# A change to a kernel

A Trainium2 kernel in raw Bass. Each change is traced through the code before it is run; then its result is given, and at the end why.

## The inputs

From the reference program:

~~~python
D_MODEL = 2048
BATCH = 1
SEQ = 256
DEPTH = 2
GRID_W = 64
HEAD_DIM = 128
A_HEADS = 8
A_KV_HEADS = 2
B_HEADS = 4
B_Q_LORA = 512
B_KV_LORA = 256
B_NOPE = 128
B_ROPE = 64
B_V = 128
C_HEADS = 4
WIN_ROWS = 8
WIN_COLS = 16
D_MIX = A_HEADS * HEAD_DIM + B_HEADS * B_V + C_HEADS * HEAD_DIM
Q_BLOCK = 128
ROPE_THETA = 10000.0
NORM_EPS = 1e-6
IN_SPLITS = (
    A_HEADS * HEAD_DIM,
    A_KV_HEADS * HEAD_DIM,
    A_KV_HEADS * HEAD_DIM,
    A_HEADS * HEAD_DIM,
    B_Q_LORA,
    B_KV_LORA,
    B_ROPE,
    B_HEADS * B_V,
    C_HEADS * HEAD_DIM,
    C_HEADS * HEAD_DIM,
    C_HEADS * HEAD_DIM,
    C_HEADS * HEAD_DIM,
)
D_IN = sum(IN_SPLITS)
DEPTH_2 = 1
MIX_WIDTH = D_MODEL
NSA_HEAD_DIM = 64
NSA_HEADS = (MIX_WIDTH // 2) // NSA_HEAD_DIM
NSA_KV_HEADS = max(1, NSA_HEADS // 4)
NSA_GROUP = NSA_HEADS // NSA_KV_HEADS
NSA_WIDTH = NSA_HEADS * NSA_HEAD_DIM
NSA_KV_WIDTH = NSA_KV_HEADS * NSA_HEAD_DIM
CMP_LEN = 32
CMP_STRIDE = 16
CMP_HIDDEN = 128
EPS = 1e-6
def setup_inputs(seed=0):
    out = dict(first_inputs(seed))
    for name, value in second_inputs(seed + 1).items():
        if name != "x":
            out[name + "_2"] = value
    return out
def setup_inputs(seed=0):
    import zlib
    import numpy as np
    out = dict(_drawn_inputs(seed))
    spreads = {}
    factors = {'b_q_norm': 2.673,
     'b_ada_2': 7.85,
     'g_norm_mix_2': 8.0,
     'g_norm_ffn_2': 26.553,
     'g_norm_final_2': 8.058,
     'cmp_pe_k_2': 8.0,
     'cmp_pe_v_2': 43.693,
     'cmp_k_w1_2': 3.299,
     'cmp_k_w2_2': 3.147,
     'g_nsa_out_2': 64.0,
     'g_ret_out_2': 8.0,
     'peer_u_2': 2.669}
    for name, (base, spread) in spreads.items():
        noise = np.random.default_rng([zlib.crc32(name.encode()), seed]).standard_normal(out[name].shape)
        drawn = base * np.exp(spread * noise) if base else spread * noise
        out[name] = __import__('jax').numpy.asarray(drawn.astype(out[name].dtype))
    for name, factor in factors.items():
        out[name] = (out[name] * factor).astype(out[name].dtype)
    return out
~~~

## The kernel

This version passes the check below. Parts that the changes do not touch are left out, as marked.

~~~python
from contextlib import ExitStack
import numpy as np
import concourse.bass as bass
from concourse import mybir
P = 128
F32 = mybir.dt.float32
F32R = mybir.dt.float32r
F16 = mybir.dt.float16
U32 = mybir.dt.uint32
ALU = mybir.AluOpType
ACT = mybir.ActivationFunctionType
AX = mybir.AxisListType.X
SEQ, DM = 256, 2048
T = SEQ // P
KD = DM // P
LAYERS = 2
HD = 128
# ... lines 18 to 20 left out
NSA_HEADS, NSA_D = 16, 64
CMP_LEN, CMP_STRIDE = 32, 16
NCMP = (SEQ - CMP_LEN) // CMP_STRIDE + 1
RET_HEADS = 8
PEER_HEADS, KEYS, TOPK = 8, 128, 16
PAIRS = PEER_HEADS * TOPK
MODS = 6
R = 4
UNIT = 2048
TM_G, FM_G, LAT_G, WO_G = 6, 6, 1, 4
LAYER_G = TM_G + FM_G + LAT_G + WO_G
# ... lines 32 to 39 left out
PART = KEYS // PARTS
PART_G = PART // R
EXPERT_ORDER = ("U0", "U1", "V0", "U2", "V1", "U3", "V2", "V3")
G_OF = {name: G_EXP + i * PART_G for i, name in enumerate(EXPERT_ORDER)}
# ... lines 44 to 47 left out
BATCH = 8
# ... lines 49 to 62 left out
A_Q, A_K, A_V, B_CQ, C_V, B_CKV, B_KR, TM_W = 0, 1024, 1280, 1536, 2048, 2560, 2816, 3072
# ... lines 64 to 66 left out
T_BANKS = (4, 5, 6, 7, 2, 3, 4, 5)
TM2_BANKS = (4, 5, 6, 2, 4, 5, 6, 2)
WQ_BANKS = (4, 5, 6, 7, 0, 1, 2, 3)
EARLY = (8, 13)
TM_END = B_KR + 64 - (TM_G - 1) * 512
GATE_CHUNKS = 16
C_Q, C_K, FM_C = 16, 20, 24
# ... lines 74 to 119 left out
        self.eng, self.sem, self.base, self.n = eng, sem, 0, 0
# ... lines 121 to 130 left out
ACTS = WL + 2 * UNIT
# ... lines 132 to 134 left out
def block(nc, stream, ada, cond, small, const1, const2, decays, keys, nbr_bias, g_post, g_final, x, out):
    ctx = ExitStack()
    def sb(name, shape, dt=F32):
        return ctx.enter_context(nc.sbuf_tensor(name, shape, dt))
    def sem(name):
        return ctx.enter_context(nc.semaphore(name))
    with ctx:
        X = sb("X", [P, T, DM])
# ... lines 143 to 147 left out
        gsc = sb("gsc", [P, 2, KD])
# ... lines 149 to 169 left out
        ps = ctx.enter_context(nc.psum_tensor("ps", [P, 8, 512], F32))
        def area(at, *dims, buf=BIG):
            n = int(np.prod(dims))
            v = buf[:, at:at + n]
            if len(dims) == 1:
                return v
            names = "abcd"[:len(dims)]
            spec = "p (" + " ".join(names) + ") -> p " + " ".join(names)
            return v.rearrange(spec, **dict(zip(names, dims)))
# ... lines 179 to 181 left out
        ident, one, power = small_of("ident"), small_of("one"), small_of("pow")
        g_pre = small_of("g_pre", 4, KD)
        g_cq, g_ckv = small_of("b_qn", 2, 4), small_of("b_kvn", 2, 2)
        Xn = area(ACTS, T, DM)
# ... lines 186 to 188 left out
        PT = area(ACTS, T, TM_W)
        PF = area(ACTS + 6144, FM_C, SEQ)
        OT = PF[:, 0:KD, :]
        ROT, C1 = ACTS + 12288, ACTS + 14848
# ... lines 193 to 198 stand in the diff
        qn_heads, qp_heads = [q.rearrange("p t (h q) -> p t h q", h=2) for q in (qnT, qpT)]
        knT, kpT = area(WL + 2048, 4, SEQ), area(WL + 3072, SEQ)
        prob = [area(HH + 1024 * i, 2, T, SEQ) for i in range(2)]
# ... lines 202 to 259 left out
        ss2, rstd2 = stat[:, 0:2], stat[:, 2:4]
# ... lines 261 to 278 left out
        unit_done = sem("unit_done")
# ... lines 280 to 282 left out
        x_load = [sem(f"x_load{j}") for j in range(3)]
# ... lines 284 to 286 left out
        x_done, xb_done, xg_done, grow_done = sem("x_done"), sem("xb_done"), sem("xg_done"), sem("grow_done")
        gg_done, xg_sum = sem("gg_done"), sem("xg_sum")
        ysq_done, ylast_sq, yg_done = sem("ysq_done"), sem("ylast_sq"), sem("yg_done")
        tm_free, fm_free = sem("tm_free"), sem("fm_free")
        half_done, shaped, act_passed = sem("half_done"), sem("shaped"), sem("act_passed")
        sq_done, prs_done, xn_done = sem("sq_done"), sem("prs_done"), sem("xn_done")
        ht_full, ht_act, ht_dve = sem("ht_full"), sem("ht_act"), sem("ht_dve")
        mod_sum, mod_done = sem("mod_sum"), sem("mod_done")
        dve_step, pool_step = sem("dve_step"), sem("pool_step")
# ... lines 296 to 298 left out
        qpt_full, qpt_done = sem("qpt_full"), sem("qpt_done")
        s_full, nb_done, exp_done, p_ready = sem("s_full"), sem("nb_done"), sem("exp_done"), sem("p_ready")
# ... lines 301 to 306 stand in the diff
        gsc_done, kz_done, cin_done = sem("gsc_done"), sem("kz_done"), sem("cin_done")
        hid_done, kc_full, kc_done = sem("hid_done"), sem("kc_full"), sem("kc_done")
# ... lines 309 to 334 left out
        TM_N = TM_G + WO_G
# ... lines 336 to 339 left out
        N_U = N_WQ + WQ_G * R
# ... lines 341 to 343 left out
        def _(sp):
            sp.dma_start(ring[:, 0, :], stream[0]).then_inc(w_ready[0], 16)
            sp.dma_start(SM[:, :], small).then_inc(small_ready, 16)
            sp.dma_start(X[:, 0, :], x[0, 0:P, :]).then_inc(x_load[0], 16)
            for half in range(2):
                cols = slice(half * (DM // 2), (half + 1) * (DM // 2))
                sp.dma_start(X[:, 1, cols], x[0, P:2 * P, cols]).then_inc(x_load[1 + half], 16)
# ... lines 351 to 359 left out
            for g in (G_CMP + 1, G_CMP + 2):
                for s in range(R):
                    if s < 2:
                        sp.wait_ge(lo_done, g * R + (s + 1 - R))
                    else:
                        sp.wait_ge(unit_done, g * R + (s + 1 - R))
# ... lines 366 to 376 left out
            sp.wait_ge(unit_done, G_OF["V3"] * R)
            sp.dma_start(gfin, g_final).then_inc(gfin_ready, 16)
            for j in range(4):
# ... lines 380 to 382 left out
                sp.dma_start(out[0, t * P:(t + 1) * P, cols], X[:, t, cols]).then_inc(out_done, 16)
            sp.wait_ge(out_done, 16 * 4)
        @blk.tensor
        def _(pe):
            mm = pe.matmul
            def unit(g, s):
                pe.wait_ge(w_ready[s], 16 * (g + 1))
            def settle():
                pe.sem_inc(pe_passed, 1)
            def keep_awake(n, bank):
                for _ in range(n):
                    mm(ps[:, bank, 0:P], ident, ident, start=True, stop=True)
# ... lines 395 to 410 left out
            def rows_group(g, n, pair, cols=512, use=None, layer=None, after_first=None, place=(0, 1, 2, 3), begun=0, rest=(), between=None):
                if not begun:
                    pe.wait_ge(tm_free, n + 1)
                for s in range(R):
                    if s == 1:
                        for norm, part in rest:
                            transposed(norm, part)
                    if between is not None and s:
                        between(s)
                    if s or not begun:
                        if use is not None:
                            operand_part(use, s)
                        if layer is not None:
                            norm_part(layer, s)
                        split(g, s)
                    rows_slice(g, s, pair, cols, place, 0 if s else begun, 24).then_inc(unit_done, 1)
                    if after_first is not None and s == 0:
                        after_first()
            def up(g, c, n, use=None, halves=None, free=1):
                pe.wait_ge(fm_free, n + free)
# ... lines 431 to 445 left out
                for k in range(KD):
# ... lines 447 to 449 left out
                    last = mm(ps[:, 4 + c, 0:SEQ], wl[:, c % 2, k * P:(k + 1) * P], hh[:, k, :], start=False,
                              stop=(k == KD - 1), skip_group_check=True)
                last.then_inc(unit_done, 1)
            def prenorm(i, banks):
                for b in range(8):
                    if b % 2 == 0:
                        pe.wait_ge(xn_done, i * 8 + (b + 2))
                    for kk in range(2):
                        k = 2 * b + kk
                        for t in range(T):
                            last = pe.transpose(ps[:, banks[b], kk * SEQ + t * P:kk * SEQ + (t + 1) * P],
                                                Xn[:, t, k * P:(k + 1) * P], ident)
                    last.then_inc(ht_full, 1)
            def transposed(i, part, banks=T_BANKS):
                pe.wait_ge(xn_done, i * 8 + 2 * (part + 1))
                for b in (2 * part, 2 * part + 1):
                    for kk in range(2):
# ... lines 467 to 481 stand in the diff
                        up(l * LAYER_G + i + TM_G, c, l * FM_C + i * R + c)
                pe.wait_ge(qk_ready, 2 * (l + 1))
                for b in range(5):
                    if b == 4:
                        pe.wait_ge(fm_free, (l + 1) * FM_C + R)
                    for half in range(2):
                        for t in range(T):
                            at = (2 * b + half) * HD
                            last = pe.transpose(ps[:, b, half * SEQ + t * P:half * SEQ + (t + 1) * P],
                                                PT[:, t, at:at + HD], ident)
# ... lines 492 to 500 left out
                def scores(j):
                    i, pair = j // 2, 2 * (j % 2)
# ... lines 503 to 527 left out
                last.then_inc(unit_done, 1)
# ... lines 529 to 533 left out
                last.then_inc(unit_done, 1)
# ... lines 535 to 545 left out
                last.then_inc(unit_done, 1)
# ... lines 547 to 554 left out
                last.then_inc(unit_done, 1)
# ... lines 556 to 565 left out
                for j in range(ROUNDS):
                    i, pair, buf = j // 2, 2 * (j % 2), j % 2
# ... lines 568 to 574 left out
                    if j == ROUNDS - 2:
                        pe.wait_ge(tm_free, l * TM_N + (TM_G + 1))
# ... lines 577 to 584 left out
                            pe.wait_ge(qpt_done, l + 1)
                            settle()
                        scores(j + 2)
# ... lines 588 to 593 stand in the diff
                    for hh2 in range(2):
                        h = pair + hh2
                        for kt in range(T):
                            v = (PT[:, kt, A_V + i * HD:A_V + (i + 1) * HD] if i < 2 else
                                 vB[:, kt, h * HD:(h + 1) * HD] if i == 2 else
                                 PT[:, kt, C_V + h * HD:C_V + (h + 1) * HD])
                            last = mm(ps[:, 6 + buf, hh2 * SEQ:(hh2 + 1) * SEQ], v, probT[buf][:, hh2, kt, :],
                                      start=(kt == 0), stop=(kt == 1))
# ... lines 602 to 608 stand in the diff
                for k in range(4 * part, 4 * part + 4):
                    for t in range(T):
                        last = mm(ps[:, 3 + 4 * t, 0:NGATE], hT[:, k, t * P:(t + 1) * P],
                                  c2("w_gate", KD, NGATE)[:, k, :], start=(k == 0), stop=(k == KD - 1))
                if part == 3:
                    last.then_inc(gates_full, 1)
            def between_first(s):
                if s < 3:
                    transposed(LAYERS, s + 1, TM2_BANKS)
                gates(s)
            transposed(LAYERS, 0, TM2_BANKS)
            transposed(LAYERS, 1, TM2_BANKS)
            pe.wait_ge(c2_ready, 16)
            gates(0)
            for i in range(TM2_G):
                if i == 1:
                    pe.wait_ge(gw_done, 1)
                rows_group(G_TM2 + i, N_TM2 + i, i % 2, use=None if i else LAYERS, between=None if i else between_first)
            def compress(w):
                pe.wait_ge(cin_done, w + 1)
                for u in range(2):
                    unit(G_CMP + w, 2 + u)
                    for j in range(16):
                        last = mm(ps[:, w, 0:4 * NCMP], ring[:, 2 + u, j * P:(j + 1) * P],
                                  cmp_in[w][:, :, 16 * u + j, :], start=(u == 0 and j == 0), stop=(u == 1 and j == 15))
                    last.then_inc(unit_done, 1)
            def compressed_keys():
                pe.wait_ge(hid_done, 1)
                mm(ps[:, 2, 0:4 * NCMP], c2("w2k"), hid[:, 0:4 * NCMP], start=True, stop=True).then_inc(kc_full, 1)
# ... lines 638 to 711 left out
            pe.wait_ge(fm_free, N_WQ + R - 1)
            for i in range(8):
# ... lines 714 to 734 left out
                else:
                    pe.wait_ge(fm_free, N_WQ + R)
# ... lines 737 to 752 left out
            def nsa_rows(c):
                for t in range(T):
                    src = onsa[:, t * NSA_HEADS + 2 * c:t * NSA_HEADS + 2 * c + 2, :].rearrange("p a b -> p (a b)")
# ... lines 756 to 855 left out
            def down_last(g):
                split(g, R - 1)
                b = (R - 1) % 2
                for n, (t, d) in enumerate(BANK_ORDER):
# ... lines 860 to 863 left out
                    last.then_inc(y_ready if n < 7 else unit_done, 1)
# ... lines 865 to 881 left out
            def down_half_last(g, c, p):
                split(g, c)
                for t in range(T):
# ... lines 885 to 891 left out
                    last.then_inc(unit_done if t else half_ready, 1)
            def down_half_unit(g, c, p, first, free=None):
                split(g, c)
                for i2 in range(2):
                    for t in range(T):
                        if t and not i2 and free is not None:
                            pe.wait_ge(fm_free, free)
# ... lines 899 to 904 left out
                last.then_inc(unit_done, 1)
            def down_halves(q):
                pe.wait_ge(g_used, (q + 1) * PART)
                for p in range(2):
# ... lines 909 to 911 left out
                    def slots(i, first=False, end=False):
                        for c in range(R):
# ... lines 914 to 917 left out
                            if begins and c == 1:
                                pe.wait_ge(fm_free, N_U + PARTS * PART + R)
# ... lines 920 to 936 left out
            pe.wait_ge(fm_free, N_WQ + WQ_G * R - 1 + R)
            pe.wait_ge(keys_ready, 16)
            key_scores(0, 0, 12)
            pe.wait_ge(fm_free, N_U + R)
# ... lines 941 to 962 left out
        def _(act):
            def f(o, i, func, **kw):
                return nc.scalar.activation(o, i, func, **kw)
            def square_sums():
                act.wait_ge(x_load[0], 16)
                f(Xn[:, 0, :], X[:, 0, :], ACT.Square, accum_out=ss2[:, 0:1]).then_inc(sq_done, 1)
                for half in range(2):
                    act.wait_ge(x_load[1 + half], 16)
                    cols = slice(half * (DM // 2), (half + 1) * (DM // 2))
                    f(Xn[:, 1, cols], X[:, 1, cols], ACT.Square, accum_out=xs[:, half:half + 1]).then_inc(sq_done, 1)
            def prenorm(i, use, scale, shift, banks, weights=None):
                for part in range(4):
# ... lines 975 to 985 left out
                    f(hh[:, 4 * part:4 * part + 4, :], hT[:, 4 * part:4 * part + 4, :], ACT.Copy).then_inc(hh_done, 1)
            def quarters(src):
                return [src[:, 4 * part:4 * part + 4, :] for part in range(4)]
            def high_operand(parts):
                for part in range(4):
                    f(hh[:, 4 * part:4 * part + 4, :], parts[part], ACT.Copy).then_inc(hh_done, 1)
            def high(g, c, free=False, cols=512, after=None):
                act.wait_ge(w_ready[c], 16 * (g + 1))
                if not free:
                    act.wait_ge(unit_done, g * R + (c - 1) if after is None else after)
                return f(blocks(wh[:, c % 2, :], cols), blocks(ring[:, c, :], cols), ACT.Copy)
            def next_high_halves(g, c):
                g, c = g + (c + 1) // R, (c + 1) % R
                act.wait_ge(unit_done, g * R + (c - 1))
                for half, signal in ((0, hi_half), (1, hi_done)):
                    cols = slice(half * (UNIT // 2), (half + 1) * (UNIT // 2))
                    if half == 0:
                        act.wait_ge(w_ready[c], 16 * (g + 1))
# ... lines 1004 to 1009 stand in the diff
                rows_out(dst, g, col, pair, cols)
            def rows_out(dst, g, col, pair, cols=512):
                act.wait_ge(unit_done, g * R + R)
                f(dst[:, :, bass.ds(col, cols)], ps[:, 2 * pair:2 * pair + 2, 0:cols], ACT.Copy).then_inc(tm_free, 1)
# ... lines 1014 to 1021 stand in the diff
            square_sums()
            for l in range(LAYERS):
                if l:
                    next_high(l * LAYER_G, 0, True)
                for b in range(8):
                    if b == 2 and l == 0:
                        next_high(l * LAYER_G, 0, True)
                    if b == 6:
                        next_high(l * LAYER_G, 1)
                    act.wait_ge(ht_full, l * 8 + (b + 1))
                    for k in (2 * b, 2 * b + 1):
                        ins = f(hh[:, k, :], ps[:, T_BANKS[b], (k % 2) * SEQ:(k % 2 + 1) * SEQ], ACT.Copy, scale=gcol[:, k:k + 1])
                    ins.then_inc(nh_done, 1)
                if l == 0:
                    act.wait_ge(cond_ready, 16)
# ... lines 1037 to 1054 stand in the diff
                    act.wait_ge(tr_full, 8 * l + (b + 1))
                    f(qkT[:, 2 * b:2 * b + 2, :], ps[:, b, :], ACT.Copy).then_inc(tr_done, 1)
                def exps(j):
                    i, buf = j // 2, j % 2
                    act.wait_ge(nb_done, ROUNDS * l + (j + 1))
                    scale = {0: HD ** -0.5, 1: HD ** -0.5, 2: (HD + 64) ** -0.5, 3: 1.0}[i]
                    for h in range(2):
                        for t in range(T):
                            o = prob[buf][:, h, t, :]
                            src = o if i == 3 else ps[:, 2 * buf + h, t * SEQ:(t + 1) * SEQ]
                            last = f(o, src, ACT.Exp, scale=scale, bias=nb[:, buf, 2 * h + t:2 * h + t + 1],
                                     accum_out=rs[:, buf, 2 * h + t:2 * h + t + 1])
                    last.then_inc(exp_done, 1)
                def transposed_out(j):
                    act.wait_ge(t_full, ROUNDS * l + (j + 1))
                    f(probT[j % 2], ps[:, 4:6, :], ACT.Copy).then_inc(pt_done, 1)
# ... lines 1071 to 1073 left out
                act.wait_ge(unit_done, gl * R + 1)
                f(qnT, ps[:, 4:6, :], ACT.Copy).then_inc(lat_done, 1)
                act.wait_ge(unit_done, gl * R + 3)
                f(knT, ps[:, 4:6, :], ACT.Copy).then_inc(lat_done, 1)
                act.wait_ge(unit_done, gl * R + 4)
                f(vB, ps[:, 6:8, :], ACT.Copy).then_inc(lat_done, 1)
                act.sem_inc(hi_done, R)
                gw0 = l * LAYER_G + (TM_G + FM_G + LAT_G)
                def high_heads(part):
                    at = 4 * PLACE[part]
                    f(hh[:, at:at + 4, :], OT[:, 4 * part:4 * part + 4, :], ACT.Copy).then_inc(hh_done, 1)
                for j in range(ROUNDS):
                    if j == 2:
                        high(gw0, 0).then_inc(hi_done, 1)
                    if j < ROUNDS - 2:
# ... lines 1089 to 1092 left out
                        if j == 2:
                            act.wait_ge(o_done, ROUNDS * l + 2)
                            act.sem_inc(act_passed, 1)
# ... lines 1096 to 1100 left out
                act.sem_inc(act_passed, 1)
                high_heads(1)
                act.wait_ge(t_full, ROUNDS * (l + 1))
                f(probT[1], ps[:, 4:6, :], ACT.Copy).then_inc(pt_done, 1)
# ... lines 1105 to 1108 left out
                for i in range(WO_G):
                    g = l * LAYER_G + (TM_G + FM_G + LAT_G + i)
                    for c in range(R):
                        if i or c:
                            next_high(g, c)
                        if i and c == 0:
                            act.wait_ge(tm_free, l * TM_N + (TM_G + i + 2))
# ... lines 1116 to 1128 left out
                act.wait_ge(unit_done, g * R + R)
                for t in range(T):
                    if t:
                        act.wait_ge(yg_done, 5 * l + 4)
                    f(lsquares[:, t, 0:512], ps[:, 2 + t, :], ACT.Square,
                      accum_out=ypart[:, t, WO_G - 1:WO_G]).then_inc(tm_free if t else ylast_sq, 1)
# ... lines 1135 to 1156 left out
            def chunk_high(chunk):
                g, c = fm2_unit(chunk)
                late = chunk - CMP_CHUNK
                high(g, c, after=(g - 1) * R + (c + 1) if 2 <= late < 6 else None).then_inc(hi_done, 3 if late in (1, 3) else 1)
            for j in range(FM2_C):
# ... lines 1162 to 1165 left out
                if j == CMP_CHUNK + 2:
                    act.wait_ge(unit_done, G_CMP * R + R)
                    f(hid[:, 0:4 * NCMP], ps[:, 0, 0:4 * NCMP], ACT.Gelu_apprx_tanh).then_inc(hid_done, 1)
                elif j == CMP_CHUNK + 4:
                    act.wait_ge(unit_done, (G_CMP + 1) * R + R)
# ... lines 1171 to 1212 left out
            def nsa_chunks(first):
                for c in range(first, first + 4):
                    act.wait_ge(ot_full, c // 2 + 1)
                    f(OT2[0][:, c, :], ps[:, 2 + (c // 2) % 2, (c % 2) * SEQ:(c % 2 + 1) * SEQ], ACT.Copy,
                      scale=c2("g_nsa")[:, c:c + 1]).then_inc(ot_done, 1)
# ... lines 1218 to 1263 left out
            def high_v(g, c, q):
                high(g, c)
                chunk = (g - G_OF[f"V{q}"]) * R + c
# ... lines 1267 to 1289 left out
            def up_quarter(q):
                g0, dst = G_OF[f"U{q}"], act_e[q % 2]
# ... lines 1292 to 1296 left out
                g, chunk, n0 = g0 + PART_G - 1, PART - R, N_U + q * PART
# ... lines 1298 to 1395 left out
        def _(pool):
# ... lines 1397 to 1423 left out
            for j in range(3):
                pool.wait_ge(x_load[j], 16)
# ... lines 1426 to 1438 left out
            for l in range(LAYERS):
# ... lines 1440 to 1446 left out
                pool.wait_ge(unit_done, l * (LAYER_G * R) + (TM_G + FM_G) * R)
                pool.sem_inc(pool_passed, 1)
# ... lines 1449 to 1452 left out
                pl.tensor_tensor(nb8, nb8, c1("nbr")[:, None, :].to_broadcast([P, 8, SEQ]), ALU.add).then_inc(bias_masked, 1)
                modulation(l_att + ADA_ATT // 2, 2)
                pool.wait_ge(o_done, ROUNDS * (l + 1))
                pool.sem_inc(pool_passed, 1)
# ... lines 1457 to 1467 left out
                pool.wait_ge(tm_free, l * TM_N + (TM_N + 2))
                pool.sem_inc(pool_passed, 1)
# ... lines 1470 to 1473 left out
                pool.sem_inc(pool_passed, 1)
                steps(pl.tensor_scalar(xsum3, xgpart[:, :, 3], 2.0 / DM, 0.0, ALU.mult, ALU.add))
                pool.wait_ge(gg_done, 8 * l + 8)
                pool.sem_inc(pool_passed, 1)
# ... lines 1478 to 1491 left out
                pl.tensor_tensor(rstd2, ms2, power[:, 0:T], ALU.pow).then_inc(prs_done, 1)
            pool.wait_ge(x_done, T * (LAYERS + 1))
# ... lines 1494 to 1497 left out
            pool.wait_ge(unit_done, G_FM2 * R + 1)
# ... lines 1499 to 1504 left out
            pool.wait_ge(unit_done, G_WO2 * R)
# ... lines 1506 to 1518 left out
            pool.sem_inc(pool_passed, 1)
# ... lines 1520 to 1533 left out
            for p in range(4):
                cols = slice(p * 512, (p + 1) * 512)
                pool.wait_ge(y_weighted, p + 1)
                pl.tensor_tensor(X[:, 0, cols], X[:, 0, cols], ysum[1][:, 0, cols], ALU.add).then_inc(x_first, 1)
            for t in range(T):
                col = slice(t, t + 1)
# ... lines 1540 to 1547 left out
                pool.sem_inc(pool_passed, 1)
                steps(pl.tensor_scalar(ms2[:, col], ypart[:, t, 3:4], 1.0 / DM, ss2[:, col], ALU.mult, ALU.add))
                steps.done()
                pl.tensor_tensor(rstd2[:, col], ms2[:, col], power[:, 0:1], ALU.pow).then_inc(frs_done, 1)
        @blk.vector
        def _(dve):
# ... lines 1554 to 1556 left out
            def normed(block):
                cols = slice(block * 512, (block + 1) * 512)
                for t in range(T):
                    ts(Xn[:, t, cols], X[:, t, cols], rstd2[:, t:t + 1], None, ALU.mult).then_inc(xn_done, 1)
            def x_block(l, block):
# ... lines 1562 to 1573 stand in the diff
                if weights is None:
                    for block in range(4):
                        normed(block)
                else:
                    for block in range(2):
                        next_block(LAYERS - 1, block)
                def shifted(part):
                    b = 2 * part
                    dve.wait_ge(ht_full, 8 * i + (b + 1))
                    for kk in range(2):
                        k = 2 * b + kk
                        o, src = hT[:, k, :], ps[:, banks[b], kk * SEQ:(kk + 1) * SEQ]
                        ts(o, src, scale(k), shift(k), ALU.mult, ALU.add).then_inc(ht_dve, 1)
# ... lines 1587 to 1600 left out
                dve.sem_inc(dve_passed, 1)
            def quarters(src):
                return [src[:, 4 * part:4 * part + 4, :] for part in range(4)]
            def low_part(src, use, part, at=None):
# ... lines 1605 to 1607 left out
                tt(hl[:, k, :], src, hh[:, k, :].bitcast(F32), ALU.subtract).then_inc(hl_done, 1)
            def low_operand(parts, use):
# ... lines 1610 to 1612 left out
                dve.sem_inc(dve_passed, 1)
# ... lines 1614 to 1616 left out
                          ALU.subtract)
            def next_low(g, c, cols=512):
                low(g + (c + 1) // R, (c + 1) % R, cols).then_inc(lo_done, 1)
# ... lines 1620 to 1625 stand in the diff
                w = aring[:, h, :]
                stt(w, w, 1.0, crow[:, h, :], ALU.mult, ALU.mult,
                    accum_out=mod_parts[:, bass.ds(first * 2 + j, 1)]).then_inc(a_used, 1)
            def take_modulation(part):
                first, end = MOD_CUTS[part], MOD_CUTS[part + 1]
                cols = slice(first, end)
                pair = mod_parts[:, 2 * first:2 * end].rearrange("p (a b) -> p a b", b=2)
                dve.wait_ge(a_used, 2 * end + 2)
                tt(mod[:, cols], pair[:, :, 0], pair[:, :, 1], ALU.add).then_inc(mod_sum, 1)
                dve.wait_ge(mod_sum, part + 1)
                tt(mod[:, cols], mod[:, cols], small_of("b_ada")[:, cols], ALU.add).then_inc(mod_done, 1)
            def swapped(src, tmp, sin, heads, half):
# ... lines 1638 to 1640 left out
                for s in range(2):
                    st(tt(split(tmp)[:, :, :, s, :], split(src)[:, :, :, 1 - s, :],
                          s5[:, None, :, s, :].to_broadcast([P, heads, 2, half]), ALU.mult))
                st.done()
            def rotate(dst, src, tmp, cos, sin, heads, half):
                swapped(src, tmp, sin, heads, half)
                st(tt(dst, src, cos[:, None, :].to_broadcast([P, heads, cos.shape[-1]]), ALU.mult))
                st.done()
                return tt(dst, dst, tmp, ALU.add)
            low(0, 0).then_inc(lo_done, 1)
            dve.wait_ge(small_ready, 16)
            for j in range(3):
                dve.wait_ge(x_load[j], 16)
# ... lines 1654 to 1660 stand in the diff
                st(v.tensor_copy(glat[:, 4:6], g_ckv[:, l, :]))
                st.done()
            def scales(a, j):
                stt(gsc[:, a, :], mod[:, j * KD:(j + 1) * KD], 1.0, g_pre[:, LAYERS + a, :], ALU.add, ALU.mult).then_inc(gsc_done, 1)
# ... lines 1665 to 1691 stand in the diff
                dve.sem_inc(dve_passed, 1)
                dve.wait_ge(c_ready, 1)
                dve.wait_ge(c1_ready, 16)
                l_ada = l * (ADA_LAYER // 2)
                for j in range((TM_G - 2) * R):
                    if j > 1:
# ... lines 1698 to 1703 stand in the diff
                def head_squares(t):
                    sq = (rot1, rot2)[t]
                    qk = PT[:, t, 0:QK_HEADS * HD].rearrange("p (h d) -> p h d", d=HD)
                    st(tt(sq, qk, qk, ALU.mult))
                    cq = PT[:, t, B_CQ:B_CQ + 512]
                    st(stt(junk[t], cq, 1.0, cq, ALU.mult, ALU.mult, accum_out=ssq[:, 20 + t:21 + t]))
                    st.done()
                def sums_of(t):
                    sq = (rot1, rot2)[t]
                    ckv = PT[:, t, B_CKV:B_CKV + 256]
# ... lines 1714 to 1730 left out
                def gains():
                    st(tt(rot1[:, 0:8], rot1[:, 0:8], g_qk[:, l, 0, :].unsqueeze(1).to_broadcast([P, 8, HD]), ALU.mult))
                    st(tt(rot1[:, 8:10], rot1[:, 8:10], g_qk[:, l, 1, :].unsqueeze(1).to_broadcast([P, 2, HD]), ALU.mult))
# ... lines 1734 to 1736 left out
                def turn(t):
                    st(tt(heads_of(t), rot1, c1("cos", T, HD)[:, t, None, :].to_broadcast([P, QK_HEADS, HD]), ALU.mult))
                    st.done()
                    tt(heads_of(t), heads_of(t), rot2, ALU.add).then_inc(qk_ready, 1)
                    dve.wait_ge(qk_ready, l * 2 + (t + 1))
                for j in range(FM_G * R):
# ... lines 1743 to 1749 stand in the diff
                    elif j == 2:
                        sums_of(0)
                    elif j == 3:
                        head_squares(1)
                    elif j == 4:
                        sums_of(1)
                        dve.sem_inc(qss_done, 1)
# ... lines 1757 to 1770 left out
                        latents()
                    elif j == 10:
# ... lines 1773 to 1779 stand in the diff
                for k in range(6):
                    dve.wait_ge(tr_full, 8 * l + (6 + k // 2))
# ... lines 1782 to 1784 left out
                def maxima(j):
                    i, buf = j // 2, j % 2
                    dve.wait_ge(s_full, ROUNDS * l + (j + 1))
                    pair = ps[:, 2 * buf:2 * buf + 2, :]
                    src = pair.rearrange("p h (t k) -> p (h t) k", t=T)
                    scale = {0: HD ** -0.5, 1: HD ** -0.5, 2: (HD + 64) ** -0.5, 3: 1.0}[i]
                    if i == 3:
# ... lines 1792 to 1796 left out
                        src = prob[buf].rearrange("p h t k -> p (h t) k")
                    st(v.tensor_reduce(mx[:, buf, 0:4], src, AX, ALU.max))
                    st.done()
                    ts(nb[:, buf, 0:4], mx[:, buf, 0:4], -scale, None, ALU.mult).then_inc(nb_done, 1)
                def low_heads(part):
                    low_part(OT[:, 4 * part:4 * part + 4, :], l, part, PLACE[part])
                def normalise(j):
# ... lines 1804 to 1808 left out
                    tt(p4, p4, rinv[:, buf, 0:4].unsqueeze(2).to_broadcast([P, 4, SEQ]), ALU.mult).then_inc(p_ready, 1)
# ... lines 1810 to 1815 left out
                dve.wait_ge(unit_done, gl * R + 2)
# ... lines 1817 to 1829 left out
                dve.wait_ge(unit_done, gl * R + R)
                dve.sem_inc(lo_done, R)
                dve.wait_ge(shaped, (l + 1) * GATE_CHUNKS)
                g0 = l * LAYER_G + (TM_G + FM_G + LAT_G)
                for j in range(ROUNDS):
# ... lines 1835 to 1850 left out
                    tt(OT[:, heads, :].rearrange("p h k -> p (h k)"), ps[:, 6 + j % 2, :],
                       PF[:, heads, :].rearrange("p h k -> p (h k)"), ALU.mult).then_inc(o_done, 1)
# ... lines 1853 to 1857 left out
                dve.sem_inc(dve_passed, 1)
# ... lines 1859 to 1864 left out
                for j in range(WO_G * R):
# ... lines 1866 to 1876 left out
                    if i and c == 1:
# ... lines 1878 to 1881 left out
                        tt(Y[:, :, w], Y[:, :, w], gpost[:, w].unsqueeze(1).to_broadcast([P, T, 512]), ALU.mult).then_inc(yg_done, 1)
# ... lines 1883 to 1887 left out
                dve.wait_ge(unit_done, (g0 + WO_G) * R)
# ... lines 1889 to 1895 left out
                dve.sem_inc(dve_passed, 1)
# ... lines 1897 to 1919 left out
            def blocks_of(w, half, gp):
                chunk, rows = (KC, VC)[w], slice(half * 64, half * 64 + 64)
                for a in range(2):
                    src = PF2[rows, chunk + gp, :].rearrange("p (n b) -> p b n", b=16)[:, :, a:a + NCMP]
# ... lines 1924 to 1990 left out
            def padded_keys(br):
                if br == 0:
                    dve.wait_ge(zeroed, 4)
                chunk = (KS, KW)[br]
# ... lines 1995 to 2058 left out
            def normed_retention(i):
                dve.wait_ge(rrs_done, i + 1)
                for t in range(T):
                    src = ps[:, 4 + 2 * i:6 + 2 * i, :].rearrange("p b (r t e) -> p t b r e", r=2, t=T)[:, t]
# ... lines 2063 to 2137 left out
            def low_v(g, c, q):
                low(g, c)
                chunk = (g - G_OF[f"V{q}"]) * R + c
# ... lines 2141 to 2150 left out
            summed = [0]
# ... lines 2152 to 2180 left out
            for t in range(T):
# ... lines 2182 to 2201 left out
                for s in range(2):
                    for part in range(2):
                        picks, heads = slice(part * PAIRS // 2, (part + 1) * PAIRS // 2), slice(part * 4, part * 4 + 4)
                        shape = [P, PAIRS // 2, TOPK]
# ... lines 2206 to 2263 left out
            def gate_sum(n, bank, b):
                dve.wait_ge(g_full, n + 1)
                src = ps[:, bank:bank + 2, :].rearrange("p k c -> p (k c)").rearrange("p (t s i) -> p i t s", t=BATCH, s=4)
# ... lines 2267 to 2280 left out
            def gate_slots(q, g, i, begins=False, pieces=None):
                dst = act_e[(q + 1) % 2]
# ... lines 2283 to 2360 left out
            def up_quarter(q):
# ... lines 2362 to 2377 left out
                dst, chunk = act_e[q % 2], PART - R
# ... lines 2379 to 2466 left out
def col(vec):
# ... lines 2468 to 2598 left out
~~~

## The check

Each version is built for the chip and then run in the instruction-level simulator with its race detector on. The run must end, and the outputs must be finite and agree with the reference within bounds. A version can fail by a data race, a semaphore race, a deadlock, NaN or inf, wrong values, a read of memory that it has not written, or a refusal by the build. The simulator fills memory that was never written with NaN and refuses most reads of bytes that still belong to an earlier tile.

## Change 1, to the kernel above

~~~diff
--- before.py
+++ after.py
@@ -193,6 +193,7 @@
         rot1, rot2 = area(ROT, QK_HEADS, HD), area(ROT + 1280, QK_HEADS, HD)
         junk = [area(ROT + 1280, 512), area(ROT, 512)]
         krot = area(0, 2, T, 64)
+        rrow = area(256 + DM, SEQ)
         qkT = area(WH, QK_HEADS, SEQ)
         cqT, ckvT = area(WH + 2560, 4, SEQ), area(WH + 3584, 2, SEQ)
         qnT, qpT, vB = PT[:, :, 512:1024], PT[:, :, B_CQ:B_CQ + 512], PT[:, :, 0:512]
@@ -301,6 +302,7 @@
         t_full, pt_done, pv_full, o_done = sem("t_full"), sem("pt_done"), sem("pv_full"), sem("o_done")
         s_masked = sem("s_masked")
         yrs_done = sem("yrs_done")
+        rrow_full, rrow_done, fm_scaled = sem("rrow_full"), sem("rrow_done"), sem("fm_scaled")
         pe_passed, pool_passed, dve_passed = sem("pe_passed"), sem("pool_passed"), sem("dve_passed")
         decay_ready = [sem("decay_ready0"), sem("decay_ready1")]
         c2_ready, zeroed, gates_full, gw_done = sem("c2_ready"), sem("zeroed"), sem("gates_full"), sem("gw_done")
@@ -467,15 +469,25 @@
                         k = 2 * b + kk
                         for t in range(T):
                             last = pe.transpose(ps[:, banks[b], kk * SEQ + t * P:kk * SEQ + (t + 1) * P],
-                                                Xn[:, t, k * P:(k + 1) * P], ident)
+                                                X[:, t, k * P:(k + 1) * P], ident)
                     last.then_inc(ht_full, 1)
+            def root_row(l):
+                pe.wait_ge(prs_done, l + 1)
+                for t in range(T):
+                    last = mm(ps[:, 7, t * P:(t + 1) * P], rstd2[:, t:t + 1].to_broadcast([P, P]), ident, start=True, stop=True)
+                last.then_inc(rrow_full, 1)
             pe.wait_ge(small_ready, 16)
+            for j in range(3):
+                pe.wait_ge(x_load[j], 16)
             with pe.Fori(0, LAYERS) as l:
-                for part in range(3):
+                for part in range(2):
                     transposed(l, part)
                 for i in range(TM_G - 2):
-                    rows_group(l * LAYER_G + i, l * TM_N + i, i % 2, layer=None if i else l, rest=() if i else ((l, 3),))
+                    rows_group(l * LAYER_G + i, l * TM_N + i, i % 2, layer=None if i else l, rest=() if i else ((l, 2), (l, 3)))
+                root_row(l)
                 for p, cols in ((0, 512), (1, TM_END)):
+                    if p:
+                        pe.wait_ge(rrow_done, l + 1)
                     rows_group(l * LAYER_G + (TM_G - 2 + p), l * TM_N + (TM_G - 2 + p), p, cols)
                 with pe.Fori(0, FM_G) as i:
                     for c in range(R):
@@ -588,6 +600,7 @@
                     pe.wait_ge(pt_done, ROUNDS * l + (j + 1))
                     if j == 0:
                         pe.wait_ge(lat_done, 3 * l + 3)
+                        pe.wait_ge(fm_scaled, (l + 1) * FM_C)
                         settle()
                     if j >= 2:
                         pe.wait_ge(o_done, ROUNDS * l + (j - 1))
@@ -602,7 +615,8 @@
                     last.then_inc(pv_full, 1)
                 for i in range(WO_G):
                     rows_group(gw + i, l * TM_N + (TM_G + i), i % 2, use=None if i else l, place=PLACE, begun=0 if i else EARLY[1])
-                keep_awake(40, 7)
+                keep_awake(20, 7)
+            keep_awake(20, 7)
             def gates(part):
                 pe.wait_ge(hh_done, LAYERS * 4 + (part + 1))
                 settle()
@@ -1004,6 +1018,15 @@
                     f(wh[:, c % 2, cols], ring[:, c, cols], ACT.Copy).then_inc(signal, 1)
             def next_high(g, c, free=False, cols=512):
                 high(g + (c + 1) // R, (c + 1) % R, free, cols).then_inc(hi_done, 1)
+            def rooted_slots(g, col, pair, cols=512, after=512):
+                for c in range(R):
+                    next_high(g, c, False, cols if c < R - 1 else after)
+                rooted_out(g, col, pair, cols)
+            def rooted_out(g, col, pair, cols=512):
+                act.wait_ge(unit_done, g * R + R)
+                for t in range(T):
+                    last = f(PT[:, t, col:col + cols], ps[:, 2 * pair + t, 0:cols], ACT.Copy, scale=rstd2[:, t:t + 1])
+                last.then_inc(tm_free, 1)
             def rows_slots(dst, g, col, pair, free=False, cols=512, after=512):
                 for c in range(R):
                     next_high(g, c, free and c == 0, cols if c < R - 1 else after)
@@ -1014,8 +1037,11 @@
             def half_out(dst, g, c, chunk):
                 act.wait_ge(unit_done, g * R + (c + 1))
                 f(dst[:, chunk, :], ps[:, 4 + c, SEQ:2 * SEQ], ACT.Copy).then_inc(half_done, 1)
-            def shape(dst, n, chunk, func):
-                act.wait_ge(fm_free, n + (R + 1))
+            def shape(dst, n, chunk, func, summed=None):
+                if summed is None:
+                    act.wait_ge(fm_free, n + (R + 1))
+                else:
+                    act.wait_ge(summed, n + 1)
                 act.sem_inc(act_passed, 1)
                 f(dst[:, chunk, :], dst[:, chunk, :], func).then_inc(shaped, 1)
             high(0, 0, True).then_inc(hi_done, 1)
@@ -1037,18 +1063,19 @@
                     f(crow, crow, ACT.Silu).then_inc(c_ready, 1)
                 for c in range(2, R):
                     next_high(l * LAYER_G, c)
-                rows_out(PT, l * LAYER_G, 0, 0)
+                act.wait_ge(prs_done, l + 1)
+                rooted_out(l * LAYER_G, 0, 0)
                 for i in range(1, TM_G - 2):
-                    rows_slots(PT, l * LAYER_G + i, i * 512, i % 2)
+                    rooted_slots(l * LAYER_G + i, i * 512, i % 2)
                 g = l * LAYER_G + (TM_G - 2)
-                rows_slots(PT, g, (TM_G - 2) * 512, 0, after=TM_END)
-                rows_slots(PT, g + 1, (TM_G - 1) * 512, 1, cols=TM_END)
+                rooted_slots(g, (TM_G - 2) * 512, 0, after=TM_END)
+                rooted_slots(g + 1, (TM_G - 1) * 512, 1, cols=TM_END)
                 for j in range(FM_C - 1):
                     next_high(l * LAYER_G + (TM_G + j // R), j % R)
                     if j:
                         half_out(PF, l * LAYER_G + (TM_G + (j - 1) // R), (j - 1) % R, j - 1)
                     if 2 <= j < GATE_CHUNKS + 2:
-                        shape(PF, l * FM_C + (j - 2), j - 2, ACT.Silu)
+                        shape(PF, l * FM_C + (j - 2), j - 2, ACT.Silu, fm_scaled)
                 for j in (FM_C - 2, FM_C - 1):
                     half_out(PF, l * LAYER_G + (TM_G + j // R), j % R, j)
                 for b in range(0, 5, 2):
@@ -1562,12 +1589,12 @@
                 w = slice(block * 512, (block + 1) * 512)
                 for t in range(T):
                     stt(X[:, t, w], Y[:, t, w], yr[:, t:t + 1], X[:, t, w], ALU.mult, ALU.add).then_inc(
-                        x_done if block == 3 else xb_done, 1)
+                        xn_done if l + 1 < LAYERS else x_done if block == 3 else xb_done, 1)
             def next_block(l, block):
                 if block == 3:
                     dve.wait_ge(x_done, T * (l + 2))
                 else:
-                    dve.wait_ge(xb_done, 6 * l + 2 * (block + 1))
+                    dve.wait_ge(xb_done, 2 * (block + 1))
                 normed(block)
             def prenorm(i, use, scale, shift, banks, weights=None):
                 dve.wait_ge(prs_done, i + 1)
@@ -1620,6 +1647,10 @@
             def column_sum(dst, n, c, chunk):
                 dve.wait_ge(half_done, n + 1)
                 tt(dst[:, chunk, :], dst[:, chunk, :], ps[:, 4 + c, 0:SEQ], ALU.add).then_inc(fm_free, 1)
+            def rooted_sum(n, c, chunk):
+                column_sum(PF, n, c, chunk)
+                dve.wait_ge(fm_free, R + n + 1)
+                tt(PF[:, chunk, :], PF[:, chunk, :], rrow, ALU.mult).then_inc(fm_scaled, 1)
             def modulation(first, j):
                 h = j % 2
                 dve.wait_ge(a_ready[h], first * 16 + 16 * (j // 2 + 1))
@@ -1654,7 +1685,8 @@
             dve.sem_inc(tm_free, 2)
             dve.sem_inc(fm_free, 4)
             dve.sem_inc(a_used, 2)
-            dve.sem_inc(x_done, 2)
+            dve.sem_inc(x_done, 2 * LAYERS)
+            dve.sem_inc(xn_done, 8)
             def take_gains(l):
                 st(v.tensor_copy(gcol, g_pre[:, l, :]))
                 st(v.tensor_copy(glat[:, 0:4], g_cq[:, l, :]))
@@ -1665,27 +1697,16 @@
                 dve.wait_ge(gsc_done, a + 1)
             take_gains(0)
             for l in range(LAYERS):
-                dve.wait_ge(prs_done, l + 1)
-                for block in range(3):
-                    if l:
-                        if block == 2:
-                            x_block(l - 1, block)
-                        next_block(l - 1, block)
-                    else:
-                        normed(block)
                 for b in range(8):
                     dve.wait_ge(nh_done, l * 8 + (b + 1))
                     for k in (2 * b, 2 * b + 1):
                         ins = stt(hl[:, k, :], ps[:, T_BANKS[b], (k % 2) * SEQ:(k % 2 + 1) * SEQ], gcol[:, k:k + 1],
                                   hh[:, k, :].bitcast(F32), ALU.mult, ALU.subtract)
                     ins.then_inc(nl_done, 1)
+                    if l and b in (1, 3):
+                        x_block(l - 1, 2 + b // 2)
                     if b == 3:
                         next_low(l * LAYER_G, 0)
-                        if l:
-                            x_block(l - 1, 3)
-                            next_block(l - 1, 3)
-                        else:
-                            normed(3)
                     elif b == 5:
                         next_low(l * LAYER_G, 1)
                 dve.wait_ge(nl_done, l * 8 + 8)
@@ -1698,6 +1719,9 @@
                         next_low(l * LAYER_G + j // R, j % R)
                     modulation(l_ada, j)
                 for j in range(2 * R):
+                    if j == 1:
+                        dve.wait_ge(rrow_full, l + 1)
+                        v.tensor_copy(rrow, ps[:, 7, 0:SEQ]).then_inc(rrow_done, 1)
                     next_low(l * LAYER_G + (TM_G - 2 + j // R), j % R, TM_END if R - 1 <= j < 2 * R - 1 else 512)
                     if j < R + 2:
                         modulation(l_ada + (TM_G // 2 - 1) * R, j)
@@ -1743,7 +1767,9 @@
                     if j < FM_G * R - 1:
                         next_low(l * LAYER_G + (TM_G + j // R), j % R)
                     if j:
-                        column_sum(PF, l * FM_C + (j - 1), (j - 1) % R, j - 1)
+                        if j == 1:
+                            dve.wait_ge(rrow_done, l + 1)
+                        rooted_sum(l * FM_C + (j - 1), (j - 1) % R, j - 1)
                     if j == 1:
                         dve.wait_ge(tm_free, l * TM_N + (TM_G + 2))
                         head_squares(0)
@@ -1773,7 +1799,7 @@
                         turn(1)
                     for a in FM_MODS[j]:
                         modulation(l_ada + ADA_TM // 2, a)
-                column_sum(PF, l * FM_C + (FM_C - 1), R - 1, FM_C - 1)
+                rooted_sum(l * FM_C + (FM_C - 1), R - 1, FM_C - 1)
                 for b in (1, 3):
                     dve.wait_ge(tr_full, 8 * l + (b + 1))
                     v.tensor_copy(qkT[:, 2 * b:2 * b + 2, :], ps[:, b, :].rearrange("p (a b) -> p a b", a=2)).then_inc(tr_done, 1)
~~~

### Trace

1. Hunks in diff order.
 - `rrow = area(256 + DM, SEQ)`: BIG floats 2304..2559.
 - Three semaphores: `rrow_full`, `rrow_done`, `fm_scaled`.
 - PE: `transposed` reads `X` instead of `Xn`; `root_row` writes bank 7; waits on `x_load` are added; two parts come up front and two in `rest`; a `rrow_done` wait precedes p = 1.
 - PE: a `fm_scaled` wait at round 0.
 - PE: `keep_awake(40, 7)` is split into 20 per layer and 20 after the loop.
 - ACT: `rooted_slots` and `rooted_out` scale PT by `rstd2`; `shape` may wait on `fm_scaled`; the layer loop calls them.
 - DVE: `x_block` signals `xn_done` when l + 1 < LAYERS; the `xb_done` count in `next_block` changes.
 - DVE: `rooted_sum`; initial values of `x_done` (4) and `xn_done` (8).
 - DVE: the layer head loses its `prs_done` wait and its `normed` calls; `x_block` moves to b = 1 and 3; the `rrow` copy; FM sums use `rooted_sum`.

2. `rrow` space. `krot` takes 0..255 and `rrow` starts at 2304. The region table and the other users of that stretch are left out, so aliasing there stays undecided. No printed line places a live buffer on it.

3. `xn_done` counts. It starts at 8. Layer 0 waits for 2, 4, 6, 8, so all pass, and `x_load` orders the data. In layer 1 the waits are 10, 12, 14, 16. Each `x_block(0, block)` adds T = 2, giving 10, 12, 14, 16 for the four blocks. For i = LAYERS the waits are 18 and up, fed by `normed` as `next_block` runs. The count closes.

4. `x_done` and `xb_done`. `x_done` starts at 4 and `x_block(1, 3)` brings it to 6. `next_block(1, 3)` waits for 2*3 = 6 and the pool waits for T*3 = 6. `xb_done` gets 2, 4, 6 from layer 1 alone, and the wait is now 2*(block+1). Any waiter in omitted lines cannot be judged.

5. Does the new order of transposes deadlock? Layer 1: parts 0 and 1 need `xn_done` 12, from blocks 0 and 1, whose `x_block` calls are in omitted lines at the end of layer 0; the removed head called it only for 2 and 3. Slice 0 of group 0 needs b = 0, 1 from ACT and DVE. DVE runs `x_block(0, 2)` after b = 1, which admits part 2, and `x_block(0, 3)` after b = 3, which admits part 3. Parts 2 and 3 are issued at s == 1, after slice 0. DVE at b = 5 and ACT at b = 6 wait for slot 0, which PE has already issued. No cycle is visible.

6. Banks of those transposes. Part 2 uses banks 2 and 3, while group 0 uses 0 and 1. Part 3 reuses 4 and 5, last read for b = 0, 1; `norm_part(layer, 0)` sits before slice 0, and with it those reads should be complete (its body is left out). This closes as far as printed.

7. `root_row`. `mm(ps[:, 7, ...], rstd2[:, t:t + 1].to_broadcast([P, P]), ident, ...)`. As the Trainium skill's TensorE page states, a matmul is lhsT.T @ rhs, so row m, column n holds sum over k of rstd[k]*ident[k, n] = rstd[n]. That is the wanted row, the same on every partition. The second `start=True` clears bits in bank 7 but not the data of t = 0, by the PSUM page, and nothing accumulates further. The step-0 stationary is one [P, P] pattern with partitions from dim 0. `prs_done` l + 1 precedes it, so `rstd2` is written.

8. Bank 7 hand-off. DVE copies at j = 1 after `rrow_full`; before it, j = 0 asks for low(g, 1) only, needing units that PE finished before `root_row`. PE then waits `rrow_done` at p = 1, ahead of `up` with c = 3, which writes bank 7. The access is ordered.

9. `rooted_out`. ACT waits `prs_done` l + 1 before the first one, then reads banks 2*pair + t with a [P, 1] scale. Tokens lie on partitions, so rstd[t] is the right factor. Only the last of two increments `tm_free`; ScalarE's queue is strict FIFO by the PSUM page. `rstd2` is rewritten by the pool only after the `tm_free` wait at the layer's end. This holds.

10. FM path. `column_sum` raises `fm_free` to 4 + n + 1, and `rooted_sum` waits for R + n + 1 = n + 5, the same value; then it multiplies and adds one to `fm_scaled`. First trip: n = 0, wait 5. Middle: n = 12, wait 17. Last of layer 1: n = 47, wait 52. ACT at j = 2 waits `fm_scaled` 1, supplied by DVE at its j = 1 after `half_out(0)` at ACT's j = 1. Chunks 16..23 get no `shape`; PE's wait for (l + 1)*FM_C at round 0 precedes scores(2) and up, so C_Q and C_K are scaled before use. Closed.

11. `keep_awake` after the loop writes bank 7 on PE; the next transposes use `TM2_BANKS`, which has no 7, and `gates` starts there anew with `start=(k == 0)`.

12. Who else calls `transposed`? The second mixer does: `transposed(LAYERS, 0, TM2_BANKS)`, `transposed(LAYERS, 1, TM2_BANKS)`, and `transposed(LAYERS, s + 1, TM2_BANKS)` in `between_first`. There is one printed definition, and its source is now `X` for every i. The separate PE `prenorm` still reads `Xn`, but these calls do not go through it.

13. Is the lost factor restored for i = LAYERS? DVE `prenorm` still produces the normalised rows through `next_block` → `normed`, which writes `Xn` = X*rstd2. PE waits for `xn_done` 18, 20, 22, 24 and then transposes `X` itself, so `Xn` is unused on this path. DVE `shifted` forms `ts(o, src, scale(k), shift(k), ALU.mult, ALU.add)` from that bank. Its scales come per feature k, as in `scales`: (1 + mod)*g_pre. A per-feature scale, one per partition of the transposed tile, cannot carry a per-token rstd. Result: hT = x*scale + shift instead of x*rstd*scale + shift.

14. Could a later stage apply the root? The diff puts `rooted_slots`, `rooted_out` and `rooted_sum` only inside the layer loops; `rrow` is filled only in the layer loop too. The groups at `G_TM2` use hT as before, and `gates` also reads hT directly. With a nonzero shift the factor cannot be moved past hT anyway. Nothing in the diff compensates.

15. Size of the error. X here is the residual stream after two layers with post-norm additions, so its row RMS has no reason to be 1. Scores, values and gates of the second mixer change by a token-dependent factor of the normalised term. Everything stays finite, and X is ordered before `normed` by the `xb_done` and `x_done` waits, so no race or NaN arises from it.

16. Weighing. The layer part is consistent in counts, banks and algebra. The certain fault is the shared `transposed` now feeding unnormalised X to the second mixer, on every schedule. The possible alias of `rrow` and omitted `x_done` waiters rank behind it. The forecast is a run that ends with finite but wrong outputs.

Verdict before the run: it gives wrong values (chance of passing: 7 in 100).

### Result

The version failed with a data race.

~~~text
RaceCondition: Single-core race (core 0)
READ(gsc) without proper synchronization with prior op WRITE(gsc) which is DVE instruction #2, but this READ is only synchronized with DVE instructions through #0.
Prior Instruction I-11652 : DVE TensorCopy out=[dt.float32@gsc_set:[[32, 128], [1, 16]]] in=[dt.float32@SM_set+161:[[461, 128], [1, 16]]]  update:S[dve_step]++1
Current Instruction I-8065 : ACT Activation wait:S[ht_full]>=1 out=[dt.float32r@hhl_set:[[8192, 128], [1, 256]]] in=[dt.float32@ps_set+2048:[[4096, 128], [1, 256]], 0, dt.float32@gsc_set:[[32, 128], [1, 1]], 0] func=ActivationFunctionType.Copy 
~~~

## Trying a fix

The message names ACT's `Copy` with `scale=gcol[:, k:k + 1]` reading `gsc` after `ht_full` 1, while DVE `TensorCopy` #2 in `take_gains(0)` writes it from `SM`. ACT is ordered with DVE only through #0. Formerly `normed` followed `take_gains(0)` and raised `xn_done`, so PE's first transpose carried that order to ACT. The added `dve.sem_inc(xn_done, 8)` runs before the copies, and PE waits only for 2, 4, 6, 8. ACT needs a signal raised after the gains. The layer-1 call of `take_gains` is left out and likely precedes the layer head, so a signal at DVE's loop top, awaited by ACT per layer, covers both. The second mixer's unnormalised source, found in steps 12 to 14, is mended too.

~~~diff
--- before.py
+++ after.py
@@ -304,4 +304,5 @@
         yrs_done = sem("yrs_done")
         rrow_full, rrow_done, fm_scaled = sem("rrow_full"), sem("rrow_done"), sem("fm_scaled")
+        gains_ready = sem("gains_ready")
         pe_passed, pool_passed, dve_passed = sem("pe_passed"), sem("pool_passed"), sem("dve_passed")
         decay_ready = [sem("decay_ready0"), sem("decay_ready1")]
@@ -470,5 +471,5 @@
                         for t in range(T):
                             last = pe.transpose(ps[:, banks[b], kk * SEQ + t * P:kk * SEQ + (t + 1) * P],
-                                                X[:, t, k * P:(k + 1) * P], ident)
+                                                (X if banks is T_BANKS else Xn)[:, t, k * P:(k + 1) * P], ident)
                     last.then_inc(ht_full, 1)
             def root_row(l):
@@ -1050,4 +1051,5 @@
                 if l:
                     next_high(l * LAYER_G, 0, True)
+                act.wait_ge(gains_ready, l + 1)
                 for b in range(8):
                     if b == 2 and l == 0:
@@ -1698,4 +1700,5 @@
             take_gains(0)
             for l in range(LAYERS):
+                dve.sem_inc(gains_ready, 1)
                 for b in range(8):
                     dve.wait_ge(nh_done, l * 8 + (b + 1))
~~~

`st.done()` likely waits for all gain copies before DVE raises `gains_ready`, so ACT at l waits for l + 1 with the write complete. The new wait follows layer 1's first `next_high`, which DVE may need, so no cycle is visible. The second mixer reads `Xn` again, with its waits of 18 to 24 intact. Left-out lines remain the risk: another race from the early `xn_done`, the space of `rrow`, or unseen waiters on `x_done` and `xb_done`. A pass is likelier than not. Chance of passing: 66 in 100.

The patched version passed the check.

The run confirms that the four edits together pass; the patched version was not run on a chip. No run tested the `Xn` choice alone, or the layer-1 signal, which rests on a guess at where the left-out `take_gains` call stands. The patch cures the race. ACT's layer head now waits for DVE's loop top. Raising the initial `xn_done` after `take_gains(0)` would be another way to mend layer 0.

## Why change 1 failed

Before the change, `xn_done` came from `normed`, which DVE issued behind `take_gains(0)` and its `st.done()`; no other printed wait of ACT gave that order. The helper's body is left out; it likely waits on `dve_step`. The deciding rule is from the Trainium skill's overview: engines synchronise only through semaphores, and unsynchronised access is a real hazard. A chip could read stale gains; no run on a chip was made.

The trace in hindsight. Step 3 went wrong. It wrote "It starts at 8 ... so all pass, and `x_load` orders the data", and closed on counts. That covers only `X`. It never asked what else `xn_done` had carried. The diff prints `dve.sem_inc(xn_done, 8)` directly above `def take_gains(l)`, with the call `take_gains(0)` further down, and ACT's loop prints `scale=gcol[:, k:k + 1]` behind `ht_full`.

Step 16 is therefore wrong in its forecast of a run that ends and in its ranking. The layer part does keep its counts, banks and algebra, which the patched version leaves as they are, but it loses an order, and the race is met in layer 0, long before the second mixer.

Step 10 has a smaller slip. In round 0 `scores(j + 2)` is printed above the new `fm_scaled` wait, so the wait does not precede `scores(2)`; the first scores behind it are those of round 3. Its conclusion stands, because C_Q and C_K belong to i = 3, which is j = 6 and 7.

Steps 12 to 15 hold by the code: the second mixer's `transposed` did read unnormalised `X`. The patched version lacks that fault, since it picks `Xn` for banks other than `T_BANKS`. No run shows wrong values from it, because the race stopped the first check and the patch mended both at once.

To carry over. When a semaphore fed by real work is given its first counts by a bare `sem_inc`, list every buffer that its waiters, and the engines behind them, relied on that work to order, small gain columns included. For each write that no other wait already orders before its readers, place the `sem_inc` after that write completes, or give the readers a separate signal that is raised after it.
